# A change to a kernel

A Trainium2 kernel in Tile for eight cores. Each change is traced through the code before it is run; then its result is given, and at the end why.

## The inputs

From the reference program:

~~~python
D_MODEL = 1024
BATCH = 1
SEQ = 512
DEPTH = 1
PLE_DIM = 256
POOL_WIDTH = D_MODEL // 2
POOL_GROUPS = 4
POOL_GROUP_DIM = POOL_WIDTH // POOL_GROUPS
POOL_WINDOWS = (2, 4, 8, 16)
SB_HEAD_DIM = 64
SB_HEADS = (D_MODEL // 2) // SB_HEAD_DIM
SB_WIDTH = SB_HEADS * SB_HEAD_DIM
Q_BLOCK = 128
N_BRANCHES = 2
OFF_Q = POOL_WIDTH
OFF_K = OFF_Q + SB_WIDTH
OFF_V = OFF_K + SB_WIDTH
OFF_GATE = OFF_V + SB_WIDTH
IN_WIDTH = OFF_GATE + N_BRANCHES * D_MODEL
N_GROUPS = 4
EXPERTS_PER_GROUP = 8
TOP_K_IN_GROUP = 2
D_EXPERT = D_MODEL // 2
LN_EPS = 1e-5
DEEPNORM_ALPHA = (2.0 * DEPTH) ** 0.25
DEEPNORM_BETA = (8.0 * DEPTH) ** -0.25
kernel_name = "hybrid_pool_stickbreak_hmoe_deepnorm"
_drawn_inputs = setup_float32
def setup_float32(seed: int = 0) -> dict:
    key = jax.random.key(0)
    ks = jax.random.split(key, 24)
    L, D = DEPTH, D_MODEL
    def nrm(k, shape, scale):
        return jax.random.normal(k, shape, jnp.float32) * scale
    col_scale = jnp.concatenate([
        jnp.ones((POOL_WIDTH + 2 * SB_WIDTH,), jnp.float32),
        jnp.full((SB_WIDTH,), DEEPNORM_BETA, jnp.float32),
        jnp.ones((N_BRANCHES * D,), jnp.float32)])
    return {
        "x": nrm(ks[0], (BATCH, SEQ, D), 1.0),
        "p": nrm(ks[1], (DEPTH, BATCH, SEQ, PLE_DIM), 1.0),
        "w_in": nrm(ks[2], (L, D, IN_WIDTH), D ** -0.5) * col_scale,
        "w_pool": nrm(ks[3], (L, POOL_GROUPS, POOL_GROUP_DIM, POOL_GROUP_DIM), POOL_GROUP_DIM ** -0.5),
        "pool_scale": 1.0 + nrm(ks[4], (L, POOL_WIDTH), 0.1),
        "w_pu": nrm(ks[5], (L, POOL_WIDTH, D), DEEPNORM_BETA * POOL_WIDTH ** -0.5),
        "w_au": nrm(ks[6], (L, SB_WIDTH, D), DEEPNORM_BETA * SB_WIDTH ** -0.5),
        "w_o": nrm(ks[7], (L, D, D), DEEPNORM_BETA * D ** -0.5),
        "ln1_g": 1.0 + nrm(ks[8], (L, D), 0.02),
        "ln1_b": nrm(ks[9], (L, D), 0.02),
        "w_rg": nrm(ks[10], (L, D, N_GROUPS), D ** -0.5),
        "b_rg": nrm(ks[11], (L, N_GROUPS), 0.01),
        "w_re": nrm(ks[12], (L, N_GROUPS, D, EXPERTS_PER_GROUP), D ** -0.5),
        "b_re": nrm(ks[13], (L, N_GROUPS, EXPERTS_PER_GROUP), 0.01),
        "w_eg": nrm(ks[14], (L, N_GROUPS, EXPERTS_PER_GROUP, D, D_EXPERT), DEEPNORM_BETA * D ** -0.5),
        "w_eu": nrm(ks[15], (L, N_GROUPS, EXPERTS_PER_GROUP, D, D_EXPERT), DEEPNORM_BETA * D ** -0.5),
        "w_ed": nrm(ks[16], (L, N_GROUPS, EXPERTS_PER_GROUP, D_EXPERT, D), DEEPNORM_BETA * D_EXPERT ** -0.5),
        "w_pg": nrm(ks[17], (L, D, D), D ** -0.5),
        "w_pp": nrm(ks[18], (L, PLE_DIM, D), DEEPNORM_BETA * PLE_DIM ** -0.5),
        "ln2_g": 1.0 + nrm(ks[19], (L, D), 0.02),
        "ln2_b": nrm(ks[20], (L, D), 0.02),
    }
def setup_float32(seed=0):
    import zlib
    import numpy as np
    out = dict(_drawn_inputs(seed))
    spreads = {}
    factors = {'pool_scale': 4.084,
     'ln1_g': 2.983,
     'ln1_b': 2.861,
     'b_rg': 29.469,
     'b_re': 23.484,
     'ln2_g': 8.039,
     'ln2_b': 8.368}
    for name, (base, spread) in spreads.items():
        noise = np.random.default_rng([zlib.crc32(name.encode()), seed]).standard_normal(out[name].shape)
        drawn = base * np.exp(spread * noise) if base else spread * noise
        out[name] = jnp.asarray(drawn.astype(out[name].dtype))
    for name, factor in factors.items():
        out[name] = (out[name] * factor).astype(out[name].dtype)
    return out
def setup_inputs():
    return {k: jnp.asarray(v).astype(jnp.bfloat16) for k, v in setup_float32(0).items()}
~~~

## The kernel

This version passes the check below.

~~~python
import numpy as np
import ml_dtypes
from concourse import mybir
import concourse.bass as bass
ALL = ("core_a", "core_b", "hbm")
BF = mybir.dt.bfloat16
F32 = mybir.dt.float32
U32 = mybir.dt.uint32
A = mybir.AluOpType
F = mybir.ActivationFunctionType
AX = mybir.AxisListType
ds = bass.ds
ALPHA = 2.0 ** 0.25
ALPHA_HI = float(np.float32(ALPHA).astype(ml_dtypes.bfloat16))
ALPHA_LO = ALPHA - ALPHA_HI
EPS = 1e-5
CAP = 64
DEPTH = 1 << 20
G8 = [list(range(8))]
def input_shard_spec():
    return {
        "w_pu": (None, None, ALL),
        "w_au": (None, None, ALL),
        "w_eg": (None, None, ALL, None, None),
        "w_eu": (None, None, ALL, None, None),
        "w_ed": (None, None, ALL, None, None),
        "w_pg": (None, None, ALL),
        "w_pp": (None, None, ALL),
    }
def _tables():
    i = np.arange(128)
    ident = np.eye(128)
    tri = (i[:, None] < i[None, :]).astype(np.float64)
    iota = np.tile(np.arange(1, 257)[None, :], (128, 1))
    cb = np.concatenate([ident, tri, iota], axis=1).astype(ml_dtypes.bfloat16)
    desc = np.tile(np.array([4, 3, 2, 1, 0, 1, 2, 3, 4, 5, 6, 7])[None, :], (128, 1))
    gbase = np.tile(np.tile(np.arange(4) * CAP + 1, 4)[None, :], (128, 1))
    half = np.tile(np.array([-0.5, 0.0, EPS, 0.0])[None, :], (128, 1))
    cf = np.concatenate([desc, gbase, half], axis=1).astype(np.float32)
    bands, inv = [], []
    for c in range(8):
        w = 2 << (c // 2)
        t = np.arange(512)
        cnt = np.minimum(t + 1, w)
        b = ((t[:, None] > t[None, :] - w) & (t[:, None] <= t[None, :])).astype(np.float64)
        b -= np.diag(cnt)
        bands.append(np.concatenate([b[0:128, 0:128], b[128:256, 128:256], b[0:128, 128:256]], axis=1))
        inv.append(1.0 / cnt)
    return cb, cf, np.stack(bands).astype(ml_dtypes.bfloat16), np.stack(inv).astype(np.float32)
def kernel(tc, ins, outs):
    nc = tc.nc
    out = outs[0]
    cb_np, cf_np, band_np, inv_np = _tables()
    cb_d = nc.inline_tensor(cb_np, "ccb")
    cf_d = nc.inline_tensor(cf_np, "ccf")
    band_d = nc.inline_tensor(band_np, "cband")
    inv_d = nc.inline_tensor(inv_np, "cinv")
    x, p = ins["x"], ins["p"]
    w_in = ins["w_in"]
    with tc.sbuf_pool(name="sb", bufs=1) as sb, tc.psum_pool(name="ps", bufs=8) as pp:
        def T(shape, dt, name, tag=None):
            return sb.tile(shape, dt, name=name, tag=tag or name)
        def P(shape=(128, 512), dt=F32):
            return pp.tile(list(shape), dt, name="ps", tag="ps")
        mm = nc.tensor.matmul
        flow = []
        ctxs = {}
        def enter(cm):
            cc = cm.__enter__()
            ctxs[id(cc)] = cm
            return cc
        def leave(cc):
            ctxs[id(cc)].__exit__(None, None, None)
        def ld(out, in_, nbytes=1 << 16, **kw):
            d = nc.sync.dma_start(out=out, in_=in_, **kw)
            flow.append((d, nbytes))
            tot = 0
            for e, b in reversed(flow[:-1]):
                tot += b
                if tot >= DEPTH:
                    tc.add_manual_dep(d.ins, e.ins.name, mybir.DependencyInfo(mybir.DependencyClass.Sync, mybir.DependencyReason.DATA), reason="dma depth")
                    break
        def send(cc, k, dst, srcs, **pat):
            tot = 0
            for o, i in srcs:
                tot += cc.remote_dma_broadcast_einops(o, i, remote_sem=cc.sems[k], **pat)
            cc.wait_inc(cc.sems[k], tot, acquire=[dst])
        zt = T([128, 512], BF, "zt")
        nc.vector.memset(zt[:], 0.0)
        def warm(n):
            pd = P()
            for _ in range(n):
                mm(pd[:], zt[:, 0:128], zt[:], start=True, stop=True)
        warm(9)
        xT = T([128, 8, 512], BF, "xT", "r0")
        pida = nc.scalar.partition_id()
        pid = nc.sync.partition_id()
        for h in range(2):
            nc.sync.dma_start_transpose(out=xT[:, 4 * h:4 * h + 4, :], in_=x[0, :, h * 512:(h + 1) * 512])
        w_sb = T([128, 8, 512], BF, "w_sb", "r1")
        def win(c0, n, off, per):
            nc.scalar.dma_start(
                out=w_sb[:, :, c0:c0 + n],
                in_=w_in[0, :, ds(pida * per + off, n)].rearrange("(k p) c -> p k c", p=128),
            )
        win(0, 64, 512, 64)
        win(64, 64, 1024, 64)
        win(128, 64, 0, 64)
        win(192, 64, 1536, 64)
        win(256, 128, 2048, 128)
        win(384, 128, 3072, 128)
        pT = T([128, 2, 512], BF, "pT")
        nc.sync.dma_start_transpose(out=pT[:], in_=p[0, 0, :, :])
        cb = T([128, 512], BF, "cb")
        ld(cb[:], cb_d[:, :], nbytes=131072)
        ident, tri, iota = cb[:, 0:128], cb[:, 128:256], cb[:, 256:512]
        band = T([128, 384], BF, "band")
        ld(band[:], band_d[ds(pid, 1), :, :].rearrange("o p f -> (o p) f"), nbytes=98304)
        inv = T([64, 512], F32, "inv")
        ld(inv[:], inv_d[ds(pid, 1), :].to_broadcast([64, 512]), nbytes=131072)
        wpool = T([64, 4, 2, 128], BF, "wpool")
        ld(wpool[:], ins["w_pool"][0].rearrange("g (h p) d -> p g h d", p=64), nbytes=262144)
        psc = T([128, 4], BF, "psc")
        ld(psc[:], ins["pool_scale"][0, :].rearrange("(g p) -> p g", p=128), allow_slow_non_contiguous=True)
        w_pu = T([128, 4, 128], BF, "w_pu")
        ld(w_pu[:], ins["w_pu"][0].rearrange("(g p) d -> p g d", p=128), nbytes=262144)
        w_au = T([64, 8, 128], BF, "w_au")
        ld(w_au[:], ins["w_au"][0].rearrange("(r p) d -> p r d", p=64), nbytes=262144)
        cf = T([128, 32], F32, "cf")
        ld(cf[:], cf_d[:, :])
        desc4, iota8 = cf[0:64, 0:4], cf[0:64, 4:12]
        gbase, mhalf, epsv = cf[:, 12:28], cf[:, 28:29], cf[:, 29:31]
        xo = T([128, 512], BF, "xo")
        for h in range(2):
            ld(xo[h * 64:(h + 1) * 64, :], x[0, ds(pid * 64, 64), h * 512:(h + 1) * 512])
        lnr = T([1, 4, 1024], BF, "lnr", "weg2")
        for j, nm in enumerate(("ln1_g", "ln1_b", "ln2_g", "ln2_b")):
            ld(lnr[:, j, :], ins[nm][0:1, :], nbytes=2048)
        w_o = T([128, 8, 1024], BF, "w_o", "big1")
        for j in range(8):
            ld(w_o[:, j, :], ins["w_o"][0, 128 * j:128 * j + 128], nbytes=1 << 18)
        wrg = T([128, 2, 16], BF, "wrg")
        ld(wrg[:], ins["w_rg"][0].rearrange("(h q k) g -> q h (k g)", q=128, k=4), allow_slow_non_contiguous=True)
        wre = T([128, 2, 4, 32], BF, "wre")
        for h in range(2):
            ld(wre[:, h], ins["w_re"][0, :, h * 512:(h + 1) * 512, :].rearrange("g (q k) e -> q g (k e)", k=4), allow_slow_non_contiguous=True)
        rb = T([64, 36], BF, "rb")
        ld(rb[:, 0:4], ins["b_rg"][0:1, :].to_broadcast([64, 4]))
        ld(rb[:, 4:36], ins["b_re"][0:1, :, :].rearrange("o g e -> o (g e)").to_broadcast([64, 32]))
        w_pg = T([128, 8, 128], BF, "w_pg")
        ld(w_pg[:], ins["w_pg"][0].rearrange("(p k) c -> p k c", k=8), nbytes=1 << 18)
        w_pp = T([128, 2, 128], BF, "w_pp")
        ld(w_pp[:], ins["w_pp"][0].rearrange("(k p) c -> p k c", p=128))
        weg, weu, wed = [], [], []
        gu3 = T([128, 2, 8, 512], BF, "gu3", "big1")
        for g in range(4):
            a = T([128, 8, 512], BF, f"weg{g}") if g < 3 else gu3[:, 0]
            b = T([128, 8, 512], BF, f"weu{g}") if g < 3 else gu3[:, 1]
            d = T([128, 4, 1024], BF, f"wed{g}")
            weg.append(a)
            weu.append(b)
            wed.append(d)
        for q in range(2):
            for g in (2 * q, 2 * q + 1):
                for src, dst in (("w_eg", weg[g]), ("w_eu", weu[g])):
                    for j in range(4):
                        ld(dst[:, 2 * j:2 * j + 2, :], ins[src][0, g, 0, 256 * j:256 * j + 256].rearrange("(k p) f -> p k f", p=128), nbytes=1 << 18)
            for n in range(2):
                for g in (2 * q, 2 * q + 1):
                    for j in range(2):
                        ld(wed[g][:, 2 * j:2 * j + 2, n * 512:(n + 1) * 512], ins["w_ed"][0, g, 0, 256 * j:256 * j + 256, n * 512:(n + 1) * 512].rearrange("(k p) d -> p k d", p=128), nbytes=1 << 18)
        ones = T([128, 128], BF, "ones")
        nc.gpsimd.memset(ones[:], 1.0)
        mask = T([128, 512], BF, "mask")
        nc.gpsimd.memset(mask[:], 0.0)
        nc.gpsimd.affine_select(out=mask[:, 384:512], in_=mask[:, 384:512], pattern=[[-1, 128]], compare_op=A.is_gt, fill=1.0, base=0, channel_multiplier=1)
        Pt = []
        for i in range(4):
            n = 128 * (i + 1)
            t = T([128, n + 1], F32, f"Pt{i}")
            nc.gpsimd.memset(t[:, n:n + 1], 1.0)
            Pt.append(t)
        idh = T([128, 128], BF, "idh")
        idl = T([128, 128], BF, "idl")
        idf = T([128, 128], BF, "idf")
        ident32 = T([128, 128], F32, "ident32")
        pairm = T([128, 2, 64], F32, "pairm")
        nc.gpsimd.tensor_copy(out=ident32[:], in_=ident)
        nc.gpsimd.tensor_scalar(out=idh[:], in0=ident32[:], scalar1=ALPHA_HI, scalar2=None, op0=A.mult)
        nc.gpsimd.tensor_scalar(out=idl[:], in0=ident32[:], scalar1=ALPHA_LO, scalar2=None, op0=A.mult)
        nc.gpsimd.tensor_scalar(out=idf[:], in0=ident32[:], scalar1=0.5, scalar2=None, op0=A.mult)
        nc.gpsimd.tensor_tensor(out=pairm[:, 0, :], in0=ident32[:, 0:64], in1=ident32[:, 64:128], op=A.add)
        nc.gpsimd.tensor_scalar(out=pairm[:, 0, :], in0=pairm[:, 0, :], scalar1=0.5, scalar2=None, op0=A.mult)
        nc.gpsimd.tensor_copy(out=pairm[:, 1, :], in_=pairm[:, 0, :])
        pairmv = pairm[:].rearrange("p a b -> p (a b)")
        pr = T([64, 8, 512], BF, "pr", "xa")
        nc.gpsimd.tensor_copy(out=pr[0:1, 0, 0:1], in_=pT[0:1, 0, 0:1])
        nc.gpsimd.tensor_copy(out=pr[0:1, 0, 1:2], in_=xT[0:1, 7, 0:1])
        pqk = P()
        for k in range(8):
            mm(pqk[:], w_sb[:, k, 0:128], xT[:, k, :], start=k == 0, stop=k == 7)
        qT = T([64, 512], BF, "qT")
        kT = T([64, 512], BF, "kT")
        nc.vector.tensor_copy(out=qT[:], in_=pqk[0:64, :])
        nc.scalar.copy(out=kT[:], in_=pqk[64:128, :])
        puv = P((128, 4, 128))
        for i in range(4):
            for k in range(8):
                mm(puv[:, i, :], xT[:, k, i * 128:(i + 1) * 128], w_sb[:, k, 128:256], start=k == 0, stop=k == 7)
        uv = T([128, 4, 128], BF, "uv")
        nc.vector.tensor_copy(out=uv[:], in_=puv[:])
        ar3 = T([64, 8, 256], BF, "ar3")
        ar1 = T([64, 8, 256], BF, "ar1")
        t0r = T([128, 8, 64], BF, "t0r")
        t1r = T([128, 8, 64], BF, "t1r")
        c1 = enter(tc.collective(replica_groups=G8, shared_outs=[pr[:], ar3[:], ar1[:], t0r[:], t1r[:]], sems=5))
        ats = {}
        for i in (3, 2, 1, 0):
            n = 128 * (i + 1)
            z = P()
            mm(z[:, 0:n], qT[:, i * 128:(i + 1) * 128], kT[:, 0:n], start=True, stop=True)
            s = T([128, n], F32, f"sg{i}")
            nc.scalar.activation(out=s[:], in_=z[:, 0:n], func=F.Sigmoid, scale=-0.125)
            nc.vector.tensor_tensor_scan(
                out=Pt[i][:, 0:n][:, ::-1], data0=s[:, ::-1], data1=mask[:, 512 - n:512][:, ::-1], initial=1.0, op0=A.mult, op1=A.max)
            a = T([128, n], BF, f"a{i}")
            nc.vector.tensor_tensor(out=a[:], in0=Pt[i][:, 1:n + 1], in1=Pt[i][:, 0:n], op=A.subtract)
            ats[i] = a
            if i == 3:
                ppl = P((64, 4, 128))
                for t in range(4):
                    mm(ppl[:, t, :], uv[:, t, 0:64], band[:, 0:128] if t == 0 else band[:, 128:256], start=True, stop=t == 0)
                    if t:
                        mm(ppl[:, t, :], uv[:, t - 1, 0:64], band[:, 256:384], start=False, stop=True)
                ps_ = T([64, 512], BF, "ps_")
                nc.vector.tensor_tensor(out=ps_[:], in0=ppl[:].rearrange("p a t -> p (a t)"), in1=inv[:], op=A.mult)
                send(c1, 0, pr[:], [(pr[:], ps_[:])], repeat="R p t -> S p R t")
        G = [T([128, 512], F32, f"G{j}") for j in range(2)]
        pgs = [P(), P()]
        def gate_mm(j, ks):
            for k in ks:
                mm(pgs[j][:], w_sb[:, k, 256 + j * 128:384 + j * 128], xT[:, k, :], start=k == 0, stop=k == 7)
        ars = []
        pav = P((64, 512))
        att = {}
        def tr(i):
            pt = P((128, 4, 128), BF)
            for j in range(i + 1):
                nc.tensor.transpose(pt[:, j, :], ats[i][:, j * 128:(j + 1) * 128], ident)
            att[i] = T([128, i + 1, 128], BF, f"at{i}")
            nc.scalar.copy(out=att[i][:], in_=pt[:, 0:i + 1, :])
        def av(i):
            for j in range(i + 1):
                mm(pav[:, i * 128:(i + 1) * 128], uv[:, j, 64:128], att[i][:, j, :], start=j == 0, stop=j == i, skip_group_check=True)
            if i % 2 == 0:
                lo = 128 * i
                As = T([64, 256], BF, f"As{i}")
                nc.vector.tensor_copy(out=As[:], in_=pav[:, lo:lo + 256])
                ar = ar3 if i else ar1
                send(c1, 1 if i else 2, ar[:], [(ar[:], As[:])], repeat="R p t -> S p R t")
                ars.append((lo, ar))
        gate_mm(0, range(8))
        tr(3)
        nc.scalar.activation(out=G[0][:], in_=pgs[0][:], func=F.Sigmoid)
        gate_mm(1, range(4))
        av(3)
        tr(2)
        gate_mm(1, range(4, 8))
        av(2)
        tr(1)
        nc.scalar.activation(out=G[1][:], in_=pgs[1][:], func=F.Sigmoid)
        tr(0)
        av(1)
        av(0)
        pscf = T([128, 4], F32, "pscf")
        nc.gpsimd.tensor_copy(out=pscf[:], in_=psc[:])
        poT = T([128, 4, 512], BF, "poT")
        for g in range(4):
            pm = P()
            for h in range(2):
                mm(pm[:], wpool[:, g, h, :], pr[:, 2 * g + h, :], start=h == 0, stop=h == 1)
            nc.scalar.activation(out=poT[:, g, :], in_=pm[:], func=F.Copy, scale=pscf[:, g:g + 1])
        pP = P()
        for g in range(4):
            mm(pP[:], w_pu[:, g, :], poT[:, g, :], start=g == 0, stop=g == 3)
        t0 = T([128, 512], BF, "t0")
        nc.vector.tensor_tensor(out=t0[:], in0=pP[:], in1=G[0][:], op=A.mult)
        send(c1, 3, t0r[:], [(t0r[:], t0[:].rearrange("p (s t) -> p s t", s=8))], rearrange="R p S t -> S p R t")
        t1 = T([128, 512], BF, "t1")
        for lo, ar in ars:
            pA = P((128, 256))
            for r in range(8):
                mm(pA[:], w_au[:, r, :], ar[:, r, :], start=r == 0, stop=r == 7)
            nc.vector.tensor_tensor(out=t1[:, lo:lo + 256], in0=pA[:], in1=G[1][:, lo:lo + 256], op=A.mult)
        send(c1, 4, t1r[:], [(t1r[:], t1[:].rearrange("p (s t) -> p s t", s=8))], rearrange="R p S t -> S p R t")
        leave(c1)
        pX = P()
        mm(pX[:], idh[:], xo[:], start=True, stop=False, skip_group_check=True)
        mm(pX[:], idl[:], xo[:], start=False, stop=False, skip_group_check=True)
        for ti, tr in enumerate((t0r, t1r)):
            for k in range(8):
                for h in range(2):
                    mm(pX[h * 64:(h + 1) * 64, :], tr[:, k, :], w_o[:, k, h * 512:(h + 1) * 512], start=False, stop=ti == 1 and k == 7, skip_group_check=True)
        def layer_norm(src, gi, nm, outs_, mid=None, after=None):
            st = T([128, 6], F32, "st" + nm)
            mv = T([128, 2], F32, "mv" + nm)
            nc.vector.bn_stats(out=st[:], in_=src[:])
            nc.vector.bn_aggr(out=mv[:], in_=st[:])
            nc.vector.scalar_tensor_tensor(out=mv[:, 1:2], in0=mv[:, 0:1], scalar=mv[:, 0:1], in1=mv[:, 1:2], op0=A.mult, op1=A.add)
            pm = P((128, 2))
            mm(pm[:], pairmv, mv[:], start=True, stop=True)
            ms = T([128, 2], F32, "ms" + nm)
            nc.vector.tensor_tensor(out=ms[:], in0=pm[:], in1=epsv, op=A.add)
            va = T([128, 1], F32, "va" + nm)
            nc.vector.scalar_tensor_tensor(out=va[:], in0=ms[:, 0:1], scalar=ms[:, 0:1], in1=ms[:, 1:2], op0=A.mult, op1=A.subtract, reverse1=True)
            if mid:
                mid()
            rs = T([128, 1], F32, "rs" + nm)
            nc.gpsimd.tensor_tensor(out=rs[:], in0=va[:], in1=mhalf, op=A.pow)
            xg = T([128, 512], F32, "xg" + nm, "G0")
            nc.vector.scalar_tensor_tensor(out=xg[:], in0=src[:], scalar=ms[:, 0:1], in1=lnp[:, gi, :], op0=A.subtract, op1=A.mult)
            if after:
                after(xg, rs)
            for o, c0, n in outs_:
                nc.vector.scalar_tensor_tensor(out=o[:], in0=xg[:, c0:c0 + n], scalar=rs[:], in1=lnp[:, gi + 1, c0:c0 + n], op0=A.mult, op1=A.add)
        x1b = T([128, 512], BF, "x1b")
        x1f = T([128, 512], F32, "x1f")
        lnp = T([128, 4, 512], BF, "lnp")
        for j in range(4):
            pb = P()
            for h in range(2):
                mm(pb[h * 64:(h + 1) * 64, :], ones[0:1, 0:64], lnr[0:1, j, h * 512:(h + 1) * 512], start=True, stop=True, skip_group_check=True)
            nc.scalar.copy(out=lnp[:, j, :], in_=pb[:])
        hold = {}
        wrf = T([128, 2, 4, 36], F32, "wrf")
        nc.vector.tensor_copy(out=wrf[:, :, :, 0:4], in_=wrg[:].rearrange("q h (k g) -> q h k g", g=4))
        for h in range(2):
            nc.vector.tensor_copy(
                out=wrf[:, h, :, 4:36].rearrange("q k (g e) -> q k g e", e=8),
                in_=wre[:, h].rearrange("q g (k e) -> q k g e", e=8))
        def logits(xt):
            pl = P((64, 36))
            for k in range(4):
                for h in range(2):
                    mm(pl[:], xt[:, k, h * 64:(h + 1) * 64], wrf[:, h, k, :], start=(k == 0 and h == 0), stop=(k == 3 and h == 1))
            return pl
        pbt = P((128, 4, 128), BF)
        for k in range(4):
            nc.tensor.transpose(pbt[:, k, :], lnp[:, 1, k:512:4], ident)
        bt = T([128, 4, 128], F32, "bt", "G1")
        nc.scalar.copy(out=bt[:], in_=pbt[:])
        brow = T([64, 36], F32, "brow")
        def router_bias():
            pbr = logits(bt)
            nc.vector.tensor_tensor(out=brow[:], in0=pbr[:], in1=rb[:], op=A.add)
        def route(xg, rs):
            hold["rs"] = rs
            ptx = P((128, 4, 128))
            for k in range(4):
                nc.tensor.transpose(ptx[:, k, :], xg[:, k:512:4], ident32[:])
            x1t = T([128, 4, 128], F32, "x1t")
            nc.scalar.copy(out=x1t[:], in_=ptx[:])
            hold["pl"] = logits(x1t)
        layer_norm(pX, 0, "1", [(x1b, 0, 512), (x1f, 0, 512)], mid=router_bias, after=route)
        x1lo = T([128, 512], BF, "x1lo")
        nc.gpsimd.tensor_tensor(out=x1lo[:], in0=x1f[:], in1=x1b[:], op=A.subtract)
        xall = T([128, 4, 1024], BF, "xall", "r1")
        cw = T([128, 4, 4], F32, "cw")
        plr = T([64, 8, 128], BF, "plr")
        c2 = enter(tc.collective(replica_groups=G8, shared_outs=[xall[:], cw[:], plr[:]], sems=3))
        send(
            c2, 0, xall[:], [(xall[:, :, h * 512:(h + 1) * 512], x1b[h * 64:(h + 1) * 64, :]) for h in range(2)],
            repeat="R (b a) f -> S (R a) b f", sizes={"a": 16, "b": 4})
        lg = T([64, 36], F32, "lg")
        nc.vector.scalar_tensor_tensor(out=lg[:], in0=hold["pl"][:], scalar=hold["rs"][0:64, :], in1=brow[:], op0=A.mult, op1=A.add)
        rsc = T([64, 16], F32, "rsc")
        gmx, ngm, gs_, m4, e10, den, w1 = [rsc[:, i:i + 1] for i in range(7)]
        w2 = rsc[:, 7:8]
        oh4 = T([64, 4], F32, "oh4")
        sc4 = T([64, 4], F32, "sc4")
        sel = T([64, 8], F32, "sel")
        tmp = T([64, 4, 8], F32, "tmp")
        ge = T([64, 4], F32, "ge")
        v8 = T([64, 8], F32, "v8")
        i8 = T([64, 8], U32, "i8")
        if8 = T([64, 2], F32, "if8")
        oa = T([64, 8], F32, "oa")
        ob = T([64, 8], F32, "ob")
        nc.vector.tensor_reduce(out=gmx, in_=lg[:, 0:4], axis=AX.X, op=A.max)
        nc.gpsimd.tensor_scalar(out=ngm, in0=gmx, scalar1=-1.0, scalar2=None, op0=A.mult)
        nc.scalar.activation(out=ge[:], in_=lg[:, 0:4], func=F.Exp, bias=ngm, accum_out=gs_)
        nc.vector.scalar_tensor_tensor(out=sc4[:], in0=lg[:, 0:4], scalar=gmx, in1=desc4, op0=A.is_equal, op1=A.mult)
        nc.vector.tensor_reduce(out=m4, in_=sc4[:], axis=AX.X, op=A.max)
        nc.vector.tensor_scalar(out=oh4[:], in0=sc4[:], scalar1=m4, scalar2=None, op0=A.is_equal)
        nc.vector.tensor_tensor(out=tmp[:], in0=lg[:, 4:36].rearrange("p (g e) -> p g e", g=4), in1=oh4[:].unsqueeze(2).to_broadcast([64, 4, 8]), op=A.mult)
        nc.vector.tensor_reduce(out=sel[:], in_=tmp[:].rearrange("p g e -> p e g"), axis=AX.X, op=A.add)
        nc.vector.max(out=v8[:], in_=sel[:])
        nc.scalar.activation(out=e10, in_=v8[:, 0:1], func=F.Exp, scale=-1.0, bias=v8[:, 1:2])
        nc.vector.max_index(out=i8[:], in_max=v8[:], in_values=sel[:])
        nc.vector.tensor_copy(out=if8[:], in_=i8[:, 0:2])
        nc.vector.scalar_tensor_tensor(out=den, in0=e10, scalar=1.0, in1=gs_, op0=A.add, op1=A.mult)
        nc.vector.reciprocal(out=w1, in_=den)
        nc.vector.tensor_tensor(out=w2, in0=w1, in1=e10, op=A.mult)
        nc.vector.tensor_scalar(out=oa[:], in0=iota8, scalar1=if8[:, 0:1], scalar2=w1, op0=A.is_equal, op1=A.mult)
        nc.vector.tensor_scalar(out=ob[:], in0=iota8, scalar1=if8[:, 1:2], scalar2=w2, op0=A.is_equal, op1=A.mult)
        nc.vector.tensor_tensor(out=ob[:], in0=ob[:], in1=oa[:], op=A.add)
        cs = T([64, 8, 4], F32, "cs")
        nc.vector.tensor_tensor(out=cs[:], in0=ob[:].unsqueeze(2).to_broadcast([64, 8, 4]), in1=oh4[:].unsqueeze(1).to_broadcast([64, 8, 4]), op=A.mult)
        send(c2, 1, cw[:], [(cw[:], cs[:])], rearrange="R (b a) S g -> S (R a) b g", sizes={"a": 16, "b": 4})
        x1T = T([128, 8, 4, 128], BF, "x1T", "r0")
        for b in range(4):
            px = P((128, 8, 128), BF)
            for k in range(8):
                nc.tensor.transpose(px[:, k, :], xall[:, b, k:1024:8], ident)
            for k in range(0, 8, 4):
                nc.scalar.copy(out=x1T[:, k:k + 4, b, :], in_=px[:, k:k + 4, :])
        mk = T([128, 4, 4], BF, "mk")
        nc.vector.tensor_scalar(out=mk[:], in0=cw[:], scalar1=0.0, scalar2=None, op0=A.is_gt)
        ppf = P((128, 16))
        mkf = mk[:].rearrange("p b g -> p (b g)")
        nc.tensor.matmul(ppf[:], tri, mkf, start=True, stop=False, skip_group_check=True)
        for i in range(1, 4):
            nc.tensor.matmul(ppf[:, 4 * i:16], ones[:], mkf[:, 0:16 - 4 * i], start=False, stop=i == 3, skip_group_check=True)
        ok = T([128, 16], F32, "ok")
        nc.vector.scalar_tensor_tensor(out=ok[:], in0=ppf[:], scalar=float(CAP), in1=mkf, op0=A.is_lt, op1=A.mult)
        sl = T([128, 16], F32, "sl")
        nc.vector.tensor_tensor(out=sl[:], in0=ppf[:], in1=gbase, op=A.add)
        nc.vector.tensor_tensor(out=sl[:], in0=sl[:], in1=ok[:], op=A.mult)
        slot = T([128, 4], F32, "slot")
        nc.vector.tensor_reduce(out=slot[:], in_=sl[:].rearrange("p (b g) -> p b g", g=4), axis=AX.X, op=A.add)
        wt = T([128, 4], F32, "wt")
        nc.vector.tensor_reduce(out=wt[:], in_=cw[:], axis=AX.X, op=A.add)
        whl = T([128, 4, 2], BF, "whl")
        nc.vector.tensor_copy(out=whl[:, :, 0], in_=wt[:])
        nc.vector.tensor_tensor(out=whl[:, :, 1], in0=wt[:], in1=whl[:, :, 0], op=A.subtract)
        S = T([128, 4, 256], BF, "S")
        for b in range(4):
            nc.vector.tensor_scalar(out=S[:, b, :], in0=iota, scalar1=slot[:, b:b + 1], scalar2=None, op0=A.is_equal)
        pws = P((128, 2, 2))
        for q in range(2):
            for b in range(4):
                nc.tensor.matmul(pws[:, q, :], S[:, b, q * 128:(q + 1) * 128], whl[:, b, :], start=b == 0, stop=b == 3)
        ws = T([128, 2], F32, "ws")
        nc.vector.tensor_reduce(out=ws[:], in_=pws[:], axis=AX.X, op=A.add)
        pst = P((128, 2, 4, 128), BF)
        for q in range(2):
            for b in range(4):
                nc.tensor.transpose(pst[:, q, b, :], S[:, b, q * 128:(q + 1) * 128], ident)
        ST = T([128, 2, 4, 128], BF, "ST")
        nc.vector.tensor_copy(out=ST[:], in_=pst[:])
        xg = T([128, 8, 256], BF, "xgat", "poT")
        for kk in range(4):
            pg = P((128, 2, 256))
            for k2 in range(2):
                k = kk * 2 + k2
                for b in range(4):
                    nc.tensor.matmul(pg[:, k2, :], xall[:, b, k * 128:(k + 1) * 128], S[:, b, :], start=b == 0, stop=b == 3)
            if kk % 2:
                nc.scalar.copy(out=xg[:, 2 * kk:2 * kk + 2, :], in_=pg[:])
            else:
                nc.vector.tensor_copy(out=xg[:, 2 * kk:2 * kk + 2, :], in_=pg[:])
        pgt = P((128, 4, 128))
        ppp = P((128, 4, 128))
        pTv = T([128, 2, 4, 128], BF, "pTv")
        for k in range(2):
            nc.gpsimd.tensor_copy(
                out=pTv[:, k].rearrange("p b (r a) -> p b r a", a=16), in_=pT[:, k, :].rearrange("p (r b a) -> p b r a", r=8, b=4))
        for b in range(4):
            for k in range(8):
                mm(pgt[:, b, :], x1T[:, k, b, :], w_pg[:, k, :], start=k == 0, stop=k == 7)
            for k in range(2):
                mm(ppp[:, b, :], pTv[:, k, b], w_pp[:, k, :], start=k == 0, stop=k == 1)
        th = T([128, 4, 128], F32, "th", "ar1")
        nc.scalar.activation(out=th[:], in_=pgt[:], func=F.Tanh, scale=0.5)
        ple = T([128, 4, 128], BF, "ple")
        nc.vector.scalar_tensor_tensor(out=ple[:], in0=th[:], scalar=1.0, in1=ppp[:], op0=A.add, op1=A.mult)
        send(c2, 2, plr[:], [(plr[:], ple[:])], rearrange="R (S a) b c -> S (b a) R c", sizes={"a": 16, "b": 4})
        leave(c2)
        pZ = P()
        mm(pZ[:], idh[:], x1b[:], start=True, stop=False, skip_group_check=True)
        mm(pZ[:], idl[:], x1b[:], start=False, stop=False, skip_group_check=True)
        mm(pZ[:], idh[:], x1lo[:], start=False, stop=False, skip_group_check=True)
        for h in range(2):
            mm(pZ[h * 64:(h + 1) * 64, :], idf[0:64, 0:64], plr[:, 4 * h:4 * h + 4, :].rearrange("p r c -> p (r c)"), start=False, stop=False, skip_group_check=True)
        ys = T([128, 2, 1024], BF, "ys", "ar3")
        hts = []
        for g in range(4):
            ph = P((128, 2, 4, 64))
            for w, W in enumerate((weg[g], weu[g])):
                for m in range(4):
                    for k in range(8):
                        nc.tensor.matmul(ph[:, w, m, :], W[:, k, m * 128:(m + 1) * 128], xg[:, k, g * 64:(g + 1) * 64], start=k == 0, stop=k == 7)
            sg = T([128, 4, 64], F32, f"sil{g}", ("sg1", "sg2", "sg3", "Pt3")[g])
            nc.scalar.activation(out=sg[:], in_=ph[:, 0], func=F.Silu)
            ht = T([128, 4, 64], BF, f"ht{g}")
            hts.append(ht)
            nc.vector.tensor_tensor(out=ht[:], in0=sg[:], in1=ph[:, 1], op=A.mult)
            if g % 2:
                q = g // 2
                for n in range(2):
                    py = P()
                    for m in range(4):
                        for e in range(2):
                            nc.tensor.matmul(py[e * 64:(e + 1) * 64, :], hts[2 * q + e][:, m, :], wed[2 * q + e][:, m, n * 512:(n + 1) * 512], start=m == 0, stop=m == 3)
                    nc.scalar.activation(out=ys[:, q, n * 512:(n + 1) * 512], in_=py[:], func=F.Copy, scale=ws[:, q:q + 1])
        yb = T([128, 4, 1024], BF, "yb", "weu0")
        yr = T([128, 8, 512], BF, "yr", "weg0")
        O = [T([128, 8, 256], BF, f"O{j}", ("poT", "ar1")[j]) for j in range(2)]
        c3 = enter(tc.collective(replica_groups=G8, shared_outs=[yr[:], O[0][:], O[1][:]], sems=4))
        for n in range(2):
            hs = slice(n * 64, (n + 1) * 64)
            for b in range(4):
                po = P()
                for q in range(2):
                    mm(po[:], ST[:, q, b, :], ys[:, q, n * 512:(n + 1) * 512], start=q == 0, stop=q == 1)
                if b % 2:
                    nc.scalar.copy(out=yb[:, b, n * 512:(n + 1) * 512], in_=po[:])
                else:
                    nc.vector.tensor_copy(out=yb[:, b, n * 512:(n + 1) * 512], in_=po[:])
            send(c3, n, yr[hs], [(yr[hs], yb[:, :, n * 512:(n + 1) * 512])], rearrange="R (S a) b f -> S (b a) R f", sizes={"a": 16, "b": 4})
        warm(8)
        for n in range(2):
            hs = slice(n * 64, (n + 1) * 64)
            for r in range(8):
                mm(pZ[hs, :], ident[hs, hs], yr[hs, r, :], start=False, stop=r == 7, skip_group_check=True)
        ob2 = [T([128, 256], BF, f"ob2{j}") for j in range(2)]
        layer_norm(pZ, 2, "2", [(ob2[0], 0, 256), (ob2[1], 256, 256)])
        for j in range(2):
            send(c3, 2 + j, O[j][:], [(O[j][:], ob2[j][:])], repeat="R p f -> S p R f")
        leave(c3)
        for j in range(2):
            for h, eng in ((0, nc.sync), (1, nc.scalar)):
                c0 = h * 512 + j * 256
                eng.dma_start(
                    out=out[0, :, c0:c0 + 256].rearrange("(r t) f -> t r f", t=64),
                    in_=O[j][h * 64:(h + 1) * 64, :, :])
~~~

## The check

Each version is built for the chip and then run in the instruction-level simulator with its race detector on. The run must end, and the outputs must be finite and agree with the reference within bounds. A version can fail by a data race, a semaphore race, a deadlock, NaN or inf, wrong values, a read of memory that it has not written, or a refusal by the build. The simulator fills memory that was never written with NaN and refuses most reads of bytes that still belong to an earlier tile. Tile gives a tile its slot at its first write; tiles of one tag take their slots in the order in which the code first writes them, while other ready work may be reordered; a deadlock over slots is found when the kernel is built.

## Change 1, to the kernel above

~~~diff
--- before.py
+++ after.py
@@ -362,7 +362,7 @@
             nc.scalar.copy(out=x1t[:], in_=ptx[:])
             hold["pl"] = logits(x1t)
         layer_norm(pX, 0, "1", [(x1b, 0, 512), (x1f, 0, 512)], mid=router_bias, after=route)
-        x1lo = T([128, 512], BF, "x1lo")
+        x1lo = T([128, 512], BF, "x1lo", "kT")
         nc.gpsimd.tensor_tensor(out=x1lo[:], in0=x1f[:], in1=x1b[:], op=A.subtract)
         xall = T([128, 4, 1024], BF, "xall", "r1")
         cw = T([128, 4, 4], F32, "cw")
@@ -418,47 +418,87 @@
         nc.vector.tensor_scalar(out=mk[:], in0=cw[:], scalar1=0.0, scalar2=None, op0=A.is_gt)
         ppf = P((128, 16))
         mkf = mk[:].rearrange("p b g -> p (b g)")
-        nc.tensor.matmul(ppf[:], tri, mkf, start=True, stop=False, skip_group_check=True)
+        mm(ppf[:], tri, mkf, start=True, stop=False, skip_group_check=True)
         for i in range(1, 4):
-            nc.tensor.matmul(ppf[:, 4 * i:16], ones[:], mkf[:, 0:16 - 4 * i], start=False, stop=i == 3, skip_group_check=True)
-        ok = T([128, 16], F32, "ok")
-        nc.vector.scalar_tensor_tensor(out=ok[:], in0=ppf[:], scalar=float(CAP), in1=mkf, op0=A.is_lt, op1=A.mult)
-        sl = T([128, 16], F32, "sl")
-        nc.vector.tensor_tensor(out=sl[:], in0=ppf[:], in1=gbase, op=A.add)
-        nc.vector.tensor_tensor(out=sl[:], in0=sl[:], in1=ok[:], op=A.mult)
-        slot = T([128, 4], F32, "slot")
-        nc.vector.tensor_reduce(out=slot[:], in_=sl[:].rearrange("p (b g) -> p b g", g=4), axis=AX.X, op=A.add)
+            mm(ppf[:, 4 * i:16], ones[:], mkf[:, 0:16 - 4 * i], start=False, stop=i == 3, skip_group_check=True)
+        def dispatch(pos, valid):
+            ok = T([128, 16], F32, "ok")
+            nc.vector.scalar_tensor_tensor(out=ok[:], in0=pos, scalar=float(CAP), in1=valid, op0=A.is_lt, op1=A.mult)
+            sl = T([128, 16], F32, "sl")
+            nc.vector.tensor_tensor(out=sl[:], in0=pos, in1=gbase, op=A.add)
+            nc.vector.tensor_tensor(out=sl[:], in0=sl[:], in1=ok[:], op=A.mult)
+            slot = T([128, 4], F32, "slot")
+            nc.vector.tensor_reduce(out=slot[:], in_=sl[:].rearrange("p (b g) -> p b g", g=4), axis=AX.X, op=A.add)
+            S = T([128, 4, 256], BF, "S")
+            for b in range(4):
+                nc.vector.tensor_scalar(out=S[:, b, :], in0=iota, scalar1=slot[:, b:b + 1], scalar2=None, op0=A.is_equal)
+            return S
+        def gather(S):
+            xg = T([128, 8, 256], BF, "xgat", "poT")
+            for kk in range(4):
+                pg = P((128, 2, 256))
+                for k2 in range(2):
+                    k = kk * 2 + k2
+                    for b in range(4):
+                        mm(pg[:, k2, :], xall[:, b, k * 128:(k + 1) * 128], S[:, b, :], start=b == 0, stop=b == 3)
+                if kk % 2:
+                    nc.scalar.copy(out=xg[:, 2 * kk:2 * kk + 2, :], in_=pg[:])
+                else:
+                    nc.vector.tensor_copy(out=xg[:, 2 * kk:2 * kk + 2, :], in_=pg[:])
+            return xg
+        def scatter_tables(S):
+            pws = P((128, 2, 2))
+            for q in range(2):
+                for b in range(4):
+                    mm(pws[:, q, :], S[:, b, q * 128:(q + 1) * 128], whl[:, b, :], start=b == 0, stop=b == 3)
+            ws = T([128, 2], F32, "ws")
+            nc.vector.tensor_reduce(out=ws[:], in_=pws[:], axis=AX.X, op=A.add)
+            pst = P((128, 2, 4, 128), BF)
+            for q in range(2):
+                for b in range(4):
+                    nc.tensor.transpose(pst[:, q, b, :], S[:, b, q * 128:(q + 1) * 128], ident)
+            ST = T([128, 2, 4, 128], BF, "ST")
+            nc.vector.tensor_copy(out=ST[:], in_=pst[:])
+            return ws, ST
+        def experts(xg, ws):
+            ys = T([128, 2, 1024], BF, "ys", "ar3")
+            hts = []
+            for g in range(4):
+                ph = P((128, 2, 4, 64))
+                for w, W in enumerate((weg[g], weu[g])):
+                    for m in range(4):
+                        for k in range(8):
+                            mm(ph[:, w, m, :], W[:, k, m * 128:(m + 1) * 128], xg[:, k, g * 64:(g + 1) * 64], start=k == 0, stop=k == 7)
+                sg = T([128, 4, 64], F32, f"sil{g}", ("sg1", "sg2", "sg3", "Pt3")[g])
+                nc.scalar.activation(out=sg[:], in_=ph[:, 0], func=F.Silu)
+                ht = T([128, 4, 64], BF, f"ht{g}")
+                hts.append(ht)
+                nc.vector.tensor_tensor(out=ht[:], in0=sg[:], in1=ph[:, 1], op=A.mult)
+                if g % 2:
+                    q = g // 2
+                    for n in range(2):
+                        py = P()
+                        for m in range(4):
+                            for e in range(2):
+                                mm(py[e * 64:(e + 1) * 64, :], hts[2 * q + e][:, m, :], wed[2 * q + e][:, m, n * 512:(n + 1) * 512], start=m == 0, stop=m == 3)
+                        nc.scalar.activation(out=ys[:, q, n * 512:(n + 1) * 512], in_=py[:], func=F.Copy, scale=ws[:, q:q + 1])
+            return ys
+        S = dispatch(ppf[:], mkf)
         wt = T([128, 4], F32, "wt")
         nc.vector.tensor_reduce(out=wt[:], in_=cw[:], axis=AX.X, op=A.add)
         whl = T([128, 4, 2], BF, "whl")
         nc.vector.tensor_copy(out=whl[:, :, 0], in_=wt[:])
         nc.vector.tensor_tensor(out=whl[:, :, 1], in0=wt[:], in1=whl[:, :, 0], op=A.subtract)
-        S = T([128, 4, 256], BF, "S")
+        xg = gather(S)
+        ws, ST = scatter_tables(S)
+        pcur = T([128, 16], F32, "pcur")
+        nc.vector.tensor_copy(out=pcur[:], in_=ppf[:])
+        pcn = P((1, 4))
         for b in range(4):
-            nc.vector.tensor_scalar(out=S[:, b, :], in0=iota, scalar1=slot[:, b:b + 1], scalar2=None, op0=A.is_equal)
-        pws = P((128, 2, 2))
-        for q in range(2):
-            for b in range(4):
-                nc.tensor.matmul(pws[:, q, :], S[:, b, q * 128:(q + 1) * 128], whl[:, b, :], start=b == 0, stop=b == 3)
-        ws = T([128, 2], F32, "ws")
-        nc.vector.tensor_reduce(out=ws[:], in_=pws[:], axis=AX.X, op=A.add)
-        pst = P((128, 2, 4, 128), BF)
-        for q in range(2):
-            for b in range(4):
-                nc.tensor.transpose(pst[:, q, b, :], S[:, b, q * 128:(q + 1) * 128], ident)
-        ST = T([128, 2, 4, 128], BF, "ST")
-        nc.vector.tensor_copy(out=ST[:], in_=pst[:])
-        xg = T([128, 8, 256], BF, "xgat", "poT")
-        for kk in range(4):
-            pg = P((128, 2, 256))
-            for k2 in range(2):
-                k = kk * 2 + k2
-                for b in range(4):
-                    nc.tensor.matmul(pg[:, k2, :], xall[:, b, k * 128:(k + 1) * 128], S[:, b, :], start=b == 0, stop=b == 3)
-            if kk % 2:
-                nc.scalar.copy(out=xg[:, 2 * kk:2 * kk + 2, :], in_=pg[:])
-            else:
-                nc.vector.tensor_copy(out=xg[:, 2 * kk:2 * kk + 2, :], in_=pg[:])
+            mm(pcn[:], ones[:, 0:1], mkf[:, 4 * b:4 * b + 4], start=b == 0, stop=b == 3)
+        cnt = T([1, 1], mybir.dt.int32, "cnt")
+        nc.vector.tensor_reduce(out=cnt[:], in_=pcn[:], axis=AX.X, op=A.max)
+        most = nc.values_load(cnt[0:1, 0:1], min_val=0, max_val=512)
         pgt = P((128, 4, 128))
         ppp = P((128, 4, 128))
         pTv = T([128, 2, 4, 128], BF, "pTv")
@@ -482,30 +522,10 @@
         mm(pZ[:], idh[:], x1lo[:], start=False, stop=False, skip_group_check=True)
         for h in range(2):
             mm(pZ[h * 64:(h + 1) * 64, :], idf[0:64, 0:64], plr[:, 4 * h:4 * h + 4, :].rearrange("p r c -> p (r c)"), start=False, stop=False, skip_group_check=True)
-        ys = T([128, 2, 1024], BF, "ys", "ar3")
-        hts = []
-        for g in range(4):
-            ph = P((128, 2, 4, 64))
-            for w, W in enumerate((weg[g], weu[g])):
-                for m in range(4):
-                    for k in range(8):
-                        nc.tensor.matmul(ph[:, w, m, :], W[:, k, m * 128:(m + 1) * 128], xg[:, k, g * 64:(g + 1) * 64], start=k == 0, stop=k == 7)
-            sg = T([128, 4, 64], F32, f"sil{g}", ("sg1", "sg2", "sg3", "Pt3")[g])
-            nc.scalar.activation(out=sg[:], in_=ph[:, 0], func=F.Silu)
-            ht = T([128, 4, 64], BF, f"ht{g}")
-            hts.append(ht)
-            nc.vector.tensor_tensor(out=ht[:], in0=sg[:], in1=ph[:, 1], op=A.mult)
-            if g % 2:
-                q = g // 2
-                for n in range(2):
-                    py = P()
-                    for m in range(4):
-                        for e in range(2):
-                            nc.tensor.matmul(py[e * 64:(e + 1) * 64, :], hts[2 * q + e][:, m, :], wed[2 * q + e][:, m, n * 512:(n + 1) * 512], start=m == 0, stop=m == 3)
-                    nc.scalar.activation(out=ys[:, q, n * 512:(n + 1) * 512], in_=py[:], func=F.Copy, scale=ws[:, q:q + 1])
-        yb = T([128, 4, 1024], BF, "yb", "weu0")
-        yr = T([128, 8, 512], BF, "yr", "weg0")
-        O = [T([128, 8, 256], BF, f"O{j}", ("poT", "ar1")[j]) for j in range(2)]
+        ys = experts(xg, ws)
+        yb = T([128, 4, 1024], BF, "yb", "xa")
+        yr = T([128, 8, 512], BF, "yr", "r0")
+        O = [T([128, 8, 256], BF, f"O{j}", ("O0", "ar1")[j]) for j in range(2)]
         c3 = enter(tc.collective(replica_groups=G8, shared_outs=[yr[:], O[0][:], O[1][:]], sems=4))
         for n in range(2):
             hs = slice(n * 64, (n + 1) * 64)
@@ -517,6 +537,23 @@
                     nc.scalar.copy(out=yb[:, b, n * 512:(n + 1) * 512], in_=po[:])
                 else:
                     nc.vector.tensor_copy(out=yb[:, b, n * 512:(n + 1) * 512], in_=po[:])
+        with tc.If(most > CAP):
+            with tc.For_i(0, 7):
+                nc.vector.tensor_scalar(out=pcur[:], in0=pcur[:], scalar1=-float(CAP), scalar2=None, op0=A.add)
+                valid = T([128, 16], F32, "valid")
+                nc.vector.scalar_tensor_tensor(out=valid[:], in0=pcur[:], scalar=0.0, in1=mkf, op0=A.is_ge, op1=A.mult)
+                S2 = dispatch(pcur[:], valid[:])
+                xg2 = gather(S2)
+                ws2, ST2 = scatter_tables(S2)
+                ys2 = experts(xg2, ws2)
+                for n in range(2):
+                    for b in range(4):
+                        po = P()
+                        for q in range(2):
+                            mm(po[:], ST2[:, q, b, :], ys2[:, q, n * 512:(n + 1) * 512], start=q == 0, stop=q == 1)
+                        nc.vector.tensor_tensor(out=yb[:, b, n * 512:(n + 1) * 512], in0=po[:], in1=yb[:, b, n * 512:(n + 1) * 512], op=A.add)
+        for n in range(2):
+            hs = slice(n * 64, (n + 1) * 64)
             send(c3, n, yr[hs], [(yr[hs], yb[:, :, n * 512:(n + 1) * 512])], rearrange="R (S a) b f -> S (b a) R f", sizes={"a": 16, "b": 4})
         warm(8)
         for n in range(2):
~~~

### Trace

1. The hunks, in order.
 - `x1lo` moves to tag "kT" (1024 B per partition).
 - Slot computation, gather, scatter tables and experts become functions `dispatch`, `gather`, `scatter_tables`, `experts`. Tags stay "ok", "sl", "slot", "S", "poT", "ws", "ST", "ar3", "sg1".."Pt3", "ht*". The gather now precedes the tables.
 - New `pcur` [128,16] F32, PSUM `pcn` [1,4], `cnt` [1,1] int32, and `most` from `values_load`.
 - `yb` goes to "xa", `yr` to "r0", `O[0]` to its own tag "O0".
 - New `tc.If(most > CAP)` with `tc.For_i(0, 7)` adding further expert passes into `yb`. Both c3 `send` calls for `yr` move behind it.

2. `x1lo` on "kT". `kT` is [64,512] bf16 and `x1lo` is [128,512] bf16: both 1024 B per partition, and slots are sized by the largest tile of the tag. The last reader of `kT` is `mm(z[:, 0:n], qT[...], kT[:, 0:n], ...)` for i=0, long before the subtraction producing `x1lo`. Tile's release orders the two.

3. Does the space still fit? O0 adds 4096 B, so bytes per partition are summed, small tiles rounded to 32.
 - zt 1024, r0 8192, r1 8192, pT 2048, cb 1024, band 768, inv 2048, wpool 2048, psc 32, w_pu 1024, w_au 2048, cf 128, xo 1024: 29600.
 - big1 16384, wrg 64, wre 512, rb 96, w_pg 2048, w_pp 512: 49216.
 - weg0-2 24576, weu0-2 24576, wed0-3 32768: 131136.
 - ones 256, mask 1024, Pt 544+1056+1568+2080, three identities 768, ident32 512, pairm 512: 139456.
 - xa 8192, qT/kT 2048, uv 1024, ar3/ar1 8192, t0r/t1r 2048, sg 5120, a 2560, ps_ 1024, G 4096, at 2560, As 1024, pscf 32, poT 4096, t0/t1 2048: 183520.
 - Layer-norm scraps 320, x1b 1024, x1f 2048, lnp 4096, wrf 1152, brow 160, x1t 2048, old x1lo 1024, cw 64, plr 2048: 197504.
 - Router scraps 640, cs 128, mk to whl 256, S 2048, ws 32, ST 2048, pTv 2048, ple 1024, ht 2048, ob2 1024: 208800.
 - Changes: -1024 for x1lo, +4096 for O0, +64 pcur, +64 valid, +32 cnt: 212032.
 The Trainium skill's SBUF page gives about 208 KiB usable, about 212,800 B. That leaves about 800 B: tight, but it fits by this count.

4. Do the moved tags collide with live data? `yb` is 4·1024·2 = 8192 B on "xa"; `pr` is 8·512·2 = 8192 B and is last read by the `wpool` matmuls. `yr` is 8192 B on "r0"; `x1T` is 8192 B and is last read by the `pgt` matmuls, before c3 is entered. Peers write `yr` remotely, so the slot must be acquired first: `yr[:]` is in c3's `shared_outs`, the same mechanism that covered its former slot "weg0". How the collective builds its ready signal is not printed.

5. Does the loop overwrite anything needed later, or need a slot that cannot be freed? Tags first written in the body include "S", "poT", "ar3", "ST", "ws" and "sg1".."Pt3". O[0] formerly sat in "poT", which `xg2` needs inside the loop; it now has "O0". O[1] is on "ar1", which the loop does not use. `weg0` and `weu0`, read again by `experts(xg2, ws2)`, are no longer replaced by `yr` and `yb`. The outer `S`, `xg`, `ws`, `ST` and `ys` have their last reads in the gather, tables, experts and first `po` loop, all before the If.

6. PSUM slots. `ppf` now lives until `pcur` is copied. Between lie 4 `pg`, `pws` and `pst`; with `ppf` that is seven of eight, and each of the six is evacuated by a copy, reduce or activation independent of `pcur`. `pcn` comes after. `pZ` stays open across the If, leaving seven slots; the body's tiles are each evacuated in their own pass. `pZ` has its own bank, so a `start=True` elsewhere does not clear its bits. No cycle over slots appears.

7. `pcn`: lhsT `ones[:, 0:1]` is [128,1], rhs is [128,4], output [1,4]; b=0 starts and b=3 stops, so it holds four per-group counts. The max goes to int32 `cnt`. Integers up to 512 are exact in fp32, and the reduction is a max, not a low-precision sum. `values_load` bounds 0..512 contain every possible count. VectorE may read PSUM, and `cnt` is written in full before the load. The register load is on no path back into `pcn`.

8. Loop arithmetic. `ppf` counts preceding tokens of the group, 0-based. Trip 0 subtracts 64: position 63 becomes -1 and `is_ge` gives 0; 64 becomes 0 and slot `gbase`; 127 becomes 63 and is kept; 128 becomes 64 and fails `is_lt`. Trip 3 covers 256..319, trip 6 covers 448..511. With the first pass all 512 positions are met once. Unselected tokens have slot 0, which no `iota` value (1..256) equals. `pcur` carries across trips in one tile allocated outside, so each back edge sees the updated value.

9. Operands. In the loop `dispatch` gets SBUF `pcur` and F32 `valid`, all starting at partition 0, so no quadrant mismatch arises. The in-place add has one PSUM input, `po`, and SBUF `yb`; input and output addresses are identical and Tile orders it after the first copies.

10. Can cores diverge harmfully? Counts differ per core, as `cw` holds the core's own expert of each group. No `send` or `wait_inc` lies inside the If; both follow it on either branch. A core that loops only delays its peers. Semaphore amounts of c3 stay `tot` per k, with sems 0..3 used once each. A loop back edge resets Tile's loop semaphores; the remote increments for c3 are outside the body, though how their semaphores are kept apart is not printed.

11. `tc.For_i(0, 7)` passes no step, and its default is not visible here; this is a small build risk. Calling `send` per n after the If reads all of `yb`, which is written for both n by then.

12. Weighing: no data race, stale read or wrong index was found. The riskiest new access is the peers' write into `yr` on "r0", closed by `shared_outs=[yr[:], O[0][:], O[1][:]]` after the last `pgt` read of `x1T`. The remaining doubts are the margin of about 800 B and control flow within an open collective. The forecast is a pass.

Verdict before the run: it passes the check (chance of passing: 76 in 100).

### Result

The version deadlocked.

~~~text
concourse.bass_interp.DeadlockException: Deadlock detected!
Tile ps_1221 (needed by I-1192, BassTileConditionalBlock from kernel.py::540) is waiting for a slot of tag 'ps' (without tag= or offset=, a tile's tag is its name) of pool 'ps' (bufs=8); only 1 of that tag's slots is held (by ps_831), but this control-flow block can't start until as many are free as its body uses.
If the tiles on a line above must be live at the same time, raise bufs= for their tag or give some of them another tag.
Core 0, ins I-1632, InstRemoteDMABroadcastHostgenTriggerAnt from kernel.py::86 deadlocked waiting for instruction I-1603, InstTensorTensor from kernel.py::554 to complete in instruction I-1632
Core 0, ins I-1632, InstRemoteDMABroadcastHostgenTriggerAnt from kernel.py::86 deadlocked waiting for instruction I-1607, InstTensorTensor from kernel.py::554 to complete in instruction I-1632
Core 0, ins I-1633, InstRemoteWaitInc from kernel.py::87 deadlocked waiting for instruction I-1632, InstRemoteDMABroadcastHostgenTriggerAnt from kernel.py::86 to complete in instruction I-1633
Core 0, ins I-1634, InstRemoteDMABroadcastHostgenTriggerAnt from kernel.py::86 deadlocked waiting for inst
~~~

## Trying a fix

The message's 540 is `with tc.If(most > CAP):`. That block cannot start because one `ps` slot is held, by `ps_831`. The holder is likely `pZ`: it is first written before `ys = experts(xg, ws)` and read by the second `layer_norm`, after the block. One trip creates 4 `pg`, `pws`, `pst`, 4 `ph`, 4 `py` and 8 `po`: 22 tiles, so likely all eight slots are demanded. The sends at 86 and 87 wait for the add at 554, inside the block. Step 6 counted only what each pass evacuates. The change put the If inside `pZ`'s life. All slots must be free at the If: opening `pZ` after it supplies that without extra PSUM or a copy. No other PSUM tile and no body SBUF tag spans the block.

~~~diff
--- before.py
+++ after.py
@@ -517,10 +517,4 @@
         send(c2, 2, plr[:], [(plr[:], ple[:])], rearrange="R (S a) b c -> S (b a) R c", sizes={"a": 16, "b": 4})
         leave(c2)
-        pZ = P()
-        mm(pZ[:], idh[:], x1b[:], start=True, stop=False, skip_group_check=True)
-        mm(pZ[:], idl[:], x1b[:], start=False, stop=False, skip_group_check=True)
-        mm(pZ[:], idh[:], x1lo[:], start=False, stop=False, skip_group_check=True)
-        for h in range(2):
-            mm(pZ[h * 64:(h + 1) * 64, :], idf[0:64, 0:64], plr[:, 4 * h:4 * h + 4, :].rearrange("p r c -> p (r c)"), start=False, stop=False, skip_group_check=True)
         ys = experts(xg, ws)
         yb = T([128, 4, 1024], BF, "yb", "xa")
@@ -553,4 +547,10 @@
                             mm(po[:], ST2[:, q, b, :], ys2[:, q, n * 512:(n + 1) * 512], start=q == 0, stop=q == 1)
                         nc.vector.tensor_tensor(out=yb[:, b, n * 512:(n + 1) * 512], in0=po[:], in1=yb[:, b, n * 512:(n + 1) * 512], op=A.add)
+        pZ = P()
+        mm(pZ[:], idh[:], x1b[:], start=True, stop=False, skip_group_check=True)
+        mm(pZ[:], idl[:], x1b[:], start=False, stop=False, skip_group_check=True)
+        mm(pZ[:], idh[:], x1lo[:], start=False, stop=False, skip_group_check=True)
+        for h in range(2):
+            mm(pZ[h * 64:(h + 1) * 64, :], idf[0:64, 0:64], plr[:, 4 * h:4 * h + 4, :].rearrange("p r c -> p (r c)"), start=False, stop=False, skip_group_check=True)
         for n in range(2):
             hs = slice(n * 64, (n + 1) * 64)
~~~

With `pZ` first written after the body's tiles of the same tag, every `ps` tile written before the If can be released, so eight slots become free. `x1b`, `x1lo`, `plr` and the identities stay in place through the block, and the accumulation order into `pZ` is unchanged. No space is added. The remaining risk is a second fault hidden so far, in the control flow within the open collective. A pass is likely. Chance of passing: 82 in 100.

The patched version failed with a data race.

~~~text
concourse.bass_interp.WorkerRaceCondition: Worker process crashed during simulation: 1 (exit code 1), 2 (exit code 1), 3 (exit code 1), 4 (exit code 1), 5 (exit code 1), 6 (exit code 1), 7 (exit code 1)
Worker 1 raised bass_rust.PsumBankConflict: PSUM bank conflict (core 0): PE WRITE(ps_1626) and the earlier PE WRITE(ps_1626) both use PSUM bank 0, partitions 64-95, and nothing orders them: the earlier instruction is PE instruction #1235 and engine PE is only synchronized with PE instructions through #1225. PSUM collision: two Tensor Engine matmuls from different row tiles (stationary operands at SBUF partitions 0 and 64, tiling mode 64x64) write the same PSUM bank quadrant (partitions 64-127 and 64-127) without ordering. The PE array runs different row tiles of one tiling mode concurrently; o [cut]
[cut]
~~~

### A second try, on top of the first

The slot deadlock is gone, and the simulation now reaches `pZ`; the new fault comes from the first patch. `ps_1626` is likely `pZ`. The `plr` matmul for h=1 has its operands at partition 0 (`idf[0:64, 0:64]`) and writes partitions 64-127; the `yr` matmul for n=1 uses `ident[hs, hs]` at partition 64 and writes the same quadrants. Both are 64x64 row tiles. Before the move, `experts` lay between: `py` waited for `ht`, which waited for `ph` matmuls issued after the `plr` writes. Now no such wait follows, and PE #1235 is past the synchronized #1225. Only `yr` uses row tile 64 on this bank. Reading all 128 rows with the whole `ident` adds the same values without a row tile, needing no wait and keeping `pZ` behind the If.

~~~diff
--- before.py
+++ after.py
@@ -557,8 +557,6 @@
             send(c3, n, yr[hs], [(yr[hs], yb[:, :, n * 512:(n + 1) * 512])], rearrange="R (S a) b f -> S (b a) R f", sizes={"a": 16, "b": 4})
         warm(8)
-        for n in range(2):
-            hs = slice(n * 64, (n + 1) * 64)
-            for r in range(8):
-                mm(pZ[hs, :], ident[hs, hs], yr[hs, r, :], start=False, stop=r == 7, skip_group_check=True)
+        for r in range(8):
+            mm(pZ[:], ident, yr[:, r, :], start=False, stop=r == 7, skip_group_check=True)
         ob2 = [T([128, 256], BF, f"ob2{j}") for j in range(2)]
         layer_norm(pZ, 2, "2", [(ob2[0], 0, 256), (ob2[1], 256, 256)])
~~~

The whole identity has zeros off the diagonal, so each half of `pZ` still gains only its own half of `yr`, in the same order of r. Both `yr` halves are acquired, and the read waits for both. The 64x64 `plr` matmuls are then followed by 128-row matmuls, a different mode, just as full matmuls already precede them. No space is added. A rule that also rejects the mode change, or another hidden fault, is the remaining risk. Chance of passing: 85 in 100.

The patched version passed the check.

The passing run confirms both cures for the check; the patched version was not run on a chip. It does not show whether any core took the branch. Try 1's "Step 6 counted only what each pass evacuates" is wrong: that step also set `pZ` aside, "leaving seven slots". Given up: `pZ` no longer opens before `experts`, and its first `yr` matmul now needs both halves. Try 1's "The sends at 86 and 87 wait for the add at 554" is loose: the message has the send at 86 waiting for the add, while the entry at 87 is the `wait_inc`, which waits for that send. In the patched version no matmul of the printed code has operands that start at partition 64.

## Why change 1 failed

The message supplies the rule: a control-flow block "can't start until as many are free as its body uses". The cycle closes because `pZ` is released only after the matmuls that add `yr` into it and the second `layer_norm`, and `yr` needs sends that the change moved behind the block. The earlier kernel had no block, so ordinary rotation through seven slots sufficed.

Second rule, from the Trainium skill's PSUM page: different row tiles may not access one bank at the same time, and software must order them. The message reports it for row tiles of one tiling mode that write the same quadrant of a bank. The waits inside `experts` gave that order until `pZ` moved.

On a chip. The build stops while the instructions are being ordered, so no program exists and nothing reaches a chip.

The trace in hindsight. Step 6 went wrong. It wrote "`pZ` stays open across the If, leaving seven slots; the body's tiles are each evacuated in their own pass", and ended "No cycle over slots appears". That assumed the body could borrow slots one at a time, as straight-line code does, while Tile schedules the block as one unit.

Step 5 put the right question, whether the loop needs a slot that cannot be freed, but only to SBUF tags. The same question put to "ps", followed from `start=False, stop=r == 7` on `pZ` through `yr` back to the moved `send`, shows the cycle once the block's rule is known; that rule comes from the message.

Step 12 inherited the error and ranked control flow as a vague doubt. The margin of step 3, about 800 bytes, proved no obstacle: the patched version adds no space and passed.

The second fault was not in the traced version, where `pZ` was opened before `experts`. Moving accumulating matmuls calls for a fresh look at which waits lay between their row tiles.

To carry over. When a Tile `If` or loop is put between a tile's first write and its last use, check whether the slots that the body uses of that tile's tag, together with those held across the block, exceed `bufs`, and whether the tile's release depends on something issued after the block. When matmuls are moved to mend this, check that writes from different row tiles of one tiling mode to the same quadrant of a PSUM bank are still ordered, or that they no longer use different row tiles, as in the last patch.
